# A change to a kernel

A Trainium2 kernel in raw Bass. Each change is traced through the code before it is run; then its result is given, and at the end why.

## The inputs

From the reference program:

~~~python
D_MODEL = 1024
BATCH = 1
SEQ = 1024
DEPTH = 2
N_MIXERS = 2
NSA_HEADS = 16
NSA_KV_GROUPS = 4
NSA_HEAD_DIM = D_MODEL // NSA_HEADS
NSA_HPG = NSA_HEADS // NSA_KV_GROUPS
NSA_KV_W = NSA_KV_GROUPS * NSA_HEAD_DIM
N_BRANCH = 3
CMP_LEN = 32
CMP_STRIDE = 16
CMP_HIDDEN = NSA_HEAD_DIM
SLC_LEN = 64
SLC_TOPN = 8
WINDOW = 512
Q_BLOCK = 128
FORCE_SCORE = 1.0e4
NEG_BIG = -1.0e30
NSA_SPLITS = [NSA_HEADS * NSA_HEAD_DIM + k * NSA_KV_W for k in range(0, 7)]
NSA_IN_W = NSA_HEADS * NSA_HEAD_DIM + 6 * NSA_KV_W + N_BRANCH * NSA_HEADS
SG_WIDTH = 2 * D_MODEL
SG_GROUPS = 16
SG_GROUP_W = SG_WIDTH // SG_GROUPS
SG_CHUNK = 128
FFN_HIDDEN = 2816
CONV_W = 3
EPS = 1e-6
N_NSA_LAYERS = (DEPTH + 1) // 2
N_SG_LAYERS = DEPTH // 2
kernel_name = "nsa_gmlp_interleaved_convffn_trunk"
_drawn_inputs = setup_inputs
def setup_inputs(seed: int = 0) -> dict:
    key = jax.random.key(seed)
    ks = jax.random.split(key, 18)
    nrm = jax.random.normal
    f32 = jnp.float32
    D, E, F, DH = D_MODEL, SG_WIDTH, FFN_HIDDEN, NSA_HEAD_DIM
    return {
        "x": nrm(ks[0], (BATCH, SEQ, D), f32),
        "norm_gains": 1.0 + 0.02 * nrm(ks[1], (DEPTH, 4, D), f32),
        "nsa_w_in": nrm(ks[2], (N_NSA_LAYERS, D, NSA_IN_W), f32) * D ** -0.5,
        "nsa_cmp_pe": 0.1 * nrm(ks[3], (N_NSA_LAYERS, 2, CMP_LEN, DH), f32),
        "nsa_cmp_w1": nrm(ks[4], (N_NSA_LAYERS, 2, CMP_LEN * DH, CMP_HIDDEN), f32) * (CMP_LEN * DH) ** -0.5,
        "nsa_cmp_w2": nrm(ks[5], (N_NSA_LAYERS, 2, CMP_HIDDEN, DH), f32) * CMP_HIDDEN ** -0.5,
        "nsa_w_out": nrm(ks[6], (N_NSA_LAYERS, NSA_HEADS * DH, D), f32) * (NSA_HEADS * DH) ** -0.5,
        "sg_w_in": nrm(ks[7], (N_SG_LAYERS, D, 2 * E), f32) * D ** -0.5,
        "sg_ln_g": 1.0 + 0.02 * nrm(ks[8], (N_SG_LAYERS, E), f32),
        "sg_ln_b": 0.02 * nrm(ks[9], (N_SG_LAYERS, E), f32),
        "sg_w_sp": nrm(ks[10], (N_SG_LAYERS, SG_GROUPS, SG_CHUNK, SG_CHUNK), f32) * SG_CHUNK ** -0.5,
        "sg_b_sp": 1.0 + 0.02 * nrm(ks[11], (N_SG_LAYERS, SG_GROUPS, SG_CHUNK), f32),
        "sg_w_out": nrm(ks[12], (N_SG_LAYERS, E, D), f32) * E ** -0.5,
        "ffn_w_up": nrm(ks[13], (DEPTH, D, 2 * F), f32) * D ** -0.5,
        "ffn_conv_w": nrm(ks[14], (DEPTH, CONV_W, 2 * F), f32) * CONV_W ** -0.5,
        "ffn_conv_b": 0.02 * nrm(ks[15], (DEPTH, 2 * F), f32),
        "ffn_w_down": nrm(ks[16], (DEPTH, F, D), f32) * F ** -0.5,
    }
def setup_inputs(seed=0):
    import zlib
    import numpy as np
    out = dict(_drawn_inputs(seed))
    spreads = {}
    factors = {}
    for name, (base, spread) in spreads.items():
        noise = np.random.default_rng([zlib.crc32(name.encode()), seed]).standard_normal(out[name].shape)
        drawn = base * np.exp(spread * noise) if base else spread * noise
        out[name] = __import__('jax').numpy.asarray(drawn.astype(out[name].dtype))
    for name, factor in factors.items():
        out[name] = (out[name] * factor).astype(out[name].dtype)
    return out
~~~

## The kernel

This version passes the check below. Parts that the changes do not touch are left out, as marked.

~~~python
from contextlib import ExitStack
import concourse.bass as bass
from concourse import mybir
ALU = mybir.AluOpType
ACT = mybir.ActivationFunctionType
AX = mybir.AxisListType
F32 = mybir.dt.float32
F32R = mybir.dt.float32r
BF16 = mybir.dt.bfloat16
P = 128
D = 1024
T = 1024
NT = T // P
KD = D // P
HALF = 512
EPS = 1e-6
HEADS, GROUPS, DH = 16, 4, 64
HPG = HEADS // GROUPS
SCALE = DH ** -0.5
CMP_LEN, CMP_STRIDE = 32, 16
NCMP = (T - CMP_LEN) // CMP_STRIDE + 1
SLC_LEN, TOPN, WINDOW = 64, 8, 512
NSLC = T // SLC_LEN
FIRST_SEL = TOPN * SLC_LEN // P
FORCE, NEG = 1.0e4, -1.0e30
GATES = 3 * HEADS
KVW = GROUPS * DH
F = 2816
KF = F // P
E = 2 * D
KE = E // P
FM_TILES = (HEADS * DH + 4 * KVW) // P
BASE = 16640
CONST_AT, H_AT, Y_AT, WORK = 0, 4, 68, 100
class Chip:
    def __init__(self, nc, ctx):
        self.nc, self.tensors, self.in_stage = nc, {}, []
        self.banks = ctx.enter_context(nc.psum_tensor("banks", [P, 8, HALF], F32))
        self.ident = self.at("ident", CONST_AT, [P, P])
        self.ident_bf = self.at("ident_bf", CONST_AT + 0.5, [P, P], BF16)
        self.causal = self.at("causal", CONST_AT + 0.75, [P, P], BF16)
        self.too_old = self.at("too_old", CONST_AT + 1.0, [P, P], BF16)
        self.eps = self.at("eps", CONST_AT + 1.25, [P, 1])
        self.gates = self.at("gates", CONST_AT + 1.5, [P, NT, GATES])
        self.hT = [self.at(n, H_AT + 32 * j, [P, KD, T], F32R) for j, n in enumerate(("hT_hi", "hT_lo"))]
        self.y = self.at("y", Y_AT, [P, NT, D])
    def semaphore(self, name):
        self.in_stage.append(self.nc.alloc_semaphore(name=name))
        return self.in_stage[-1]
    def end_stage(self):
        self.nc.clear_and_free_semaphores(self.in_stage)
        self.nc.all_engine_barrier()
        self.in_stage = []
    def at(self, name, kb, shape, dt=F32):
        if name not in self.tensors:
            self.tensors[name] = self.nc.alloc_sbuf_tensor_at(name, shape, dt, offset=BASE + int(kb * 1024))
        return self.tensors[name]
def pair(ap):
    return ap.rearrange("p a c -> p (a c)")
def make_constants(nc, chip, pool, filled, cut):
    nc.gpsimd.memset(chip.eps[:], EPS).then_inc(filled, 1)
    for m in (chip.ident, chip.ident_bf, chip.causal, chip.too_old):
        nc.gpsimd.memset(m[:], 0.0).then_inc(filled, 1)
    pool.wait_ge(filled, 5)
    for m in (chip.ident, chip.ident_bf):
        nc.gpsimd.affine_select(out=m[:], in_=m[:], compare_op=ALU.not_equal, fill=1.0, base=0,
                                pattern=[[-1, P]], channel_multiplier=1).then_inc(cut, 1)
    nc.gpsimd.affine_select(out=chip.causal[:], in_=chip.causal[:], compare_op=ALU.is_ge, fill=NEG, base=0,
                            pattern=[[-1, P]], channel_multiplier=1).then_inc(cut, 1)
    nc.gpsimd.affine_select(out=chip.too_old[:], in_=chip.too_old[:], compare_op=ALU.is_gt, fill=NEG, base=0,
                            pattern=[[1, P]], channel_multiplier=-1).then_inc(cut, 1)
    pool.wait_ge(cut, 4)
class Norm:
    PER_LOAD = 2
    def __init__(self, nc, chip, tag, x_in, x_out=None, post_gain=None, pre_gain=None, y_done=None,
                 x_at=WORK, rest_at=WORK + 32, lag=4, coming=(), coming_after=None):
        sem = lambda n: chip.semaphore(f"{tag}_{n}")
        self.nc, self.chip, self.x_in, self.x_out, self.y_done = nc, chip, x_in, x_out, y_done
        self.post_gain, self.pre_gain, self.lag = post_gain, pre_gain, lag
        self.coming, self.coming_after, self.came = coming, coming_after, sem("came")
        self.x_loaded = [sem(f"x_loaded{j}") for j in range(NT // self.PER_LOAD)]
        self.gains_loaded, self.x_stored = sem("gains_loaded"), sem("x_stored")
        self.y_squared, self.y_root, self.y_inverse, self.y_normed = (
            sem("y_squared"), sem("y_root"), sem("y_inverse"), sem("y_normed"))
        self.x_new, self.x_squared, self.x_root, self.x_inverse = (
            sem("x_new"), sem("x_squared"), sem("x_root"), sem("x_inverse"))
        self.x_normed, self.turned, self.hi_done, self.lo_done = (
            sem("x_normed"), sem("turned"), sem("hi_done"), sem("lo_done"))
        self.x = chip.at(f"norm_x_{x_at}", x_at, [P, NT, D])
        self.g_post = chip.at(f"norm_g_post_{rest_at}", rest_at, [P, D])
        self.g_pre = chip.at(f"norm_g_pre_{rest_at}", rest_at + 4, [P, D])
        self.junk = chip.at(f"norm_junk_{rest_at}", rest_at + 8, [P, D], BF16)
        self.stats = chip.at(f"norm_stats_{rest_at}", rest_at + 10, [P, 6, NT])
        self.gains = 16 * ((post_gain is not None) + (pre_gain is not None))
    def stat(self, j, n):
        return self.stats[:, j, n:n + 1]
    def sync(self, sp):
        m = self.PER_LOAD
        if self.post_gain is not None:
            sp.dma_start(self.g_post[:], self.post_gain.broadcast_to([P, D])).then_inc(self.gains_loaded, 16)
        for j in range(NT // m):
            sp.dma_start(self.x[:, m * j:m * j + m, :],
                         self.x_in[m * j * P:m * (j + 1) * P, :].rearrange("(n p) d -> p n d", p=P)).then_inc(self.x_loaded[j], 16)
            if j == 0 and self.pre_gain is not None:
                sp.dma_start(self.g_pre[:], self.pre_gain.broadcast_to([P, D])).then_inc(self.gains_loaded, 16)
        if self.coming_after is None:
            self.fetch_coming(sp)
        if self.x_out is not None:
            for n in range(NT):
                sp.wait_ge(self.x_new, n + 1)
                sp.dma_start(self.x_out[n * P:(n + 1) * P, :], self.x[:, n, :]).then_inc(self.x_stored, 16)
            if self.coming_after is not None:
                sp.wait_ge(*self.coming_after)
                self.fetch_coming(sp)
            sp.wait_ge(self.x_stored, 16 * NT)
        if self.coming:
            sp.wait_ge(self.came, 16 * len(self.coming))
    def fetch_coming(self, sp):
        for buffer, source in self.coming:
            sp.dma_start(buffer, source).then_inc(self.came, 16)
    def scalar(self, act, before=None):
        nc, chip, y, x = self.nc, self.chip, self.chip.y, self.x
        done = [0]
        def root_mean_square(j, source, squared, root, n):
            if done[0]:
                act.wait_ge(*done[1])
            nc.scalar.activation(self.junk[:], source, ACT.Square, accum_out=self.stat(j, n)).then_inc(squared, 1)
            act.wait_ge(squared, n + 1)
            nc.scalar.activation(self.stat(j + 1, n), self.stat(j, n), ACT.Sqrt, bias=chip.eps[:, 0:1],
                                 scale=1.0 / D).then_inc(root, 1)
            done[:] = [1, (squared, n + 1)]
        for s in range(NT + self.lag):
            if before is not None and s < NT:
                before(s)
            if self.post_gain is not None and s < NT:
                if self.y_done is not None:
                    act.wait_ge(self.y_done[0], self.y_done[1] + s + 1)
                root_mean_square(0, y[:, s, :], self.y_squared, self.y_root, s)
            n = s - 2
            if self.pre_gain is not None and 0 <= n < NT:
                if self.post_gain is not None:
                    act.wait_ge(self.x_new, n + 1)
                else:
                    act.wait_ge(self.x_loaded[n // self.PER_LOAD], 16)
                root_mean_square(3, x[:, n, :], self.x_squared, self.x_root, n)
            n = s - self.lag
            if self.pre_gain is not None and 0 <= n < NT:
                act.wait_ge(self.turned, n + 1)
                b = 2 * (n % 2)
                nc.scalar.activation(chip.hT[0][:, :, n * P:(n + 1) * P],
                                     chip.banks[:, b:b + 2, :].rearrange("p a (k t) -> p (a k) t", t=P),
                                     ACT.Copy).then_inc(self.hi_done, 1)
    def gpsimd(self, pool):
        if self.post_gain is None:
            return
        for n in range(NT):
            if n % self.PER_LOAD == 0:
                pool.wait_ge(self.x_loaded[n // self.PER_LOAD], 16)
            pool.wait_ge(self.y_normed, n + 1)
            self.nc.gpsimd.tensor_tensor(self.x[:, n, :], self.x[:, n, :], self.chip.y[:, n, :], ALU.add).then_inc(self.x_new, 1)
    def vector(self, dve, before=None):
        nc, chip, y, x = self.nc, self.chip, self.chip.y, self.x
        hT_hi, hT_lo = chip.hT
        def normed(j, source, root, inverse, gain, done, n):
            dve.wait_ge(root, n + 1)
            nc.vector.reciprocal(self.stat(j + 2, n), self.stat(j + 1, n)).then_inc(inverse, 1)
            dve.wait_ge(inverse, n + 1)
            nc.vector.scalar_tensor_tensor(out=y[:, n, :], in0=source, scalar=self.stat(j + 2, n), in1=gain[:],
                                           op0=ALU.mult, op1=ALU.mult).then_inc(done, 1)
        for s in range(NT + self.lag + 1):
            if before is not None and s < NT:
                before(s)
            if s == 0:
                dve.wait_ge(self.gains_loaded, self.gains)
            if self.post_gain is not None and 0 <= s - 1 < NT:
                normed(0, y[:, s - 1, :], self.y_root, self.y_inverse, self.g_post, self.y_normed, s - 1)
            if self.pre_gain is not None and 0 <= s - 3 < NT:
                normed(3, x[:, s - 3, :], self.x_root, self.x_inverse, self.g_pre, self.x_normed, s - 3)
            n = s - self.lag - 1
            if self.pre_gain is not None and 0 <= n < NT:
                dve.wait_ge(self.hi_done, n + 1)
                b = 2 * (n % 2)
                nc.vector.tensor_tensor(hT_lo[:, :, n * P:(n + 1) * P],
                                        chip.banks[:, b:b + 2, :].rearrange("p a (k t) -> p (a k) t", t=P),
                                        hT_hi[:, :, n * P:(n + 1) * P].bitcast(F32), ALU.subtract).then_inc(self.lo_done, 1)
    def tensor(self, pe):
        if self.pre_gain is None:
            return
        for n in range(NT):
            pe.wait_ge(self.x_normed, n + 1)
            if n >= 2:
                pe.wait_ge(self.lo_done, n - 1)
            for k in range(KD):
                last = self.nc.tensor.transpose(self.chip.banks[:, 2 * (n % 2) + k // 4, (k % 4) * P:(k % 4 + 1) * P],
                                                self.chip.y[:, n, k * P:(k + 1) * P], self.chip.ident[:])
            last.then_inc(self.turned, 1)
def first_norm_stage(nc, chip, ctx, norm, w_fm):
    coming = [(raw[:], w_fm[c].rearrange("p (k c) -> p k c", k=KD)) for c, raw in enumerate(projection_raw(chip))]
    norm = Norm(nc, chip, coming=coming, **norm)
    filled, cut = (chip.semaphore(f"const_{n}") for n in ("filled", "cut"))
    block = ctx.enter_context(nc.Block())
    @block.gpsimd
    def _(pool):
        make_constants(nc, chip, pool, filled, cut)
    @block.sync
    def _(sp):
        norm.sync(sp)
    @block.scalar
    def _(act):
        act.wait_ge(filled, 1)
        norm.scalar(act)
    @block.vector
    def _(dve):
        norm.vector(dve)
    @block.tensor
    def _(pe):
        pe.wait_ge(cut, 4)
        norm.tensor(pe)
def feature_major_product(nc, chip, first_bank, w_hi, w_lo):
    hT_hi, hT_lo = chip.hT
    for k in range(KD):
        for j, (w, h) in enumerate(((w_hi, hT_hi), (w_hi, hT_lo), (w_lo, hT_hi))):
            for half in range(2):
                last = nc.tensor.matmul(chip.banks[:, first_bank + half, :], w[:, k, :],
                                        h[:, k, half * HALF:(half + 1) * HALF],
                                        start=(k == 0 and j == 0), stop=(k == KD - 1 and j == 2))
    return last
# ... lines 228 to 242 left out
def ffn_stage(nc, chip, ctx, tag, w_up, w_down, conv, norm):
    sem = lambda n: chip.semaphore(f"{tag}_{n}")
# ... lines 245 to 367 left out
    def _(dve):
        def fetch_taps(c, n):
            nc.vector.tensor_copy(cur[c][:], cw[:, bass.ds(n, 1), :, :].rearrange("p a s j -> p (a s) j")).then_inc(cur_ready, 1)
        def convolve(c, n):
            dve.wait_ge(cur_ready, n + 1)
            for s in range(2):
                dve.wait_ge(centre[s], n + 1)
                h = pair(up_bank[s])
                nc.vector.scalar_tensor_tensor(out=cg[s][:, 1:T], in0=h[:, 0:T - 1], scalar=cur[c][:, s, 1:2],
                                               in1=cg[s][:, 1:T], op0=ALU.mult, op1=ALU.add).then_inc(conv_step, 1)
                dve.wait_ge(conv_step, n * 2 + (s + 1))
                nc.vector.scalar_tensor_tensor(out=cg[s][:, 2:T], in0=h[:, 0:T - 2], scalar=cur[c][:, s, 0:1],
                                               in1=cg[s][:, 2:T], op0=ALU.mult, op1=ALU.add).then_inc(conv_done[s], 1)
        def gate_value(n):
            dve.wait_ge(gated_ready, n + 1)
            dve.wait_ge(conv_done[1], n + 1)
            nc.vector.tensor_tensor(prod[:], prod[:], cg[1][:], ALU.mult).then_inc(prod_ready, 1)
# ... lines 385 to 412 left out
        norm.vector(dve, before=lambda t: add_down(ROUNDS - 1, t))
# ... lines 414 to 432 left out
def down_product(nc, chip, pe, i, p_hi, p_lo, w_hi, w_lo, prod_split, w_ready, y_free, down_done, a_first=0):
# ... lines 434 to 453 left out
def gmlp_v_stage(nc, chip, ctx, w_v, v_out, w_u, w_sp):
    sem = lambda n: chip.semaphore(f"v_{n}")
# ... lines 456 to 536 left out
    def _(dve):
# ... lines 538 to 541 left out
        def normalise(t):
# ... lines 543 to 545 left out
            nc.vector.tensor_scalar(v[:, t, :], v[:, t, :], mean_var[:, t, 0:1], inv[:, t:t + 1],
                                    ALU.subtract, ALU.mult).then_inc(v_normed, 1)
# ... lines 548 to 582 left out
def gmlp_stage(nc, chip, ctx, w_u, w_down, v_in, ln_g, ln_b, b_sp, norm):
    sem = lambda n: chip.semaphore(f"sg_{n}")
# ... lines 585 to 593 left out
        sem(n) for n in ("ones_set", "rows_loaded", "sums_kept", "spread", "bias_kept"))
# ... lines 595 to 696 left out
    def _(dve):
        def fetch_gain(c, n):
            nc.vector.tensor_copy(cur[c][:], gain[:, bass.ds(n, 1)]).then_inc(cur_ready, 1)
        def combine(c, n):
# ... lines 701 to 704 left out
            nc.vector.scalar_tensor_tensor(
# ... lines 706 to 708 left out
                op0=ALU.mult, op1=ALU.add).then_inc(mix_biased, 1)
            dve.wait_ge(mix_biased, n + 1)
            dve.wait_ge(gelu_done, n + 1)
            nc.vector.tensor_tensor(prod[:], prod[:], u[:], ALU.mult).then_inc(prod_ready, 1)
# ... lines 713 to 735 left out
        norm.vector(dve, before=lambda t: add_down(ROUNDS - 1, t))
# ... lines 737 to 782 left out
def nsa_projection_stage(nc, chip, ctx, nsa, w_fm, w_tok):
    sem = lambda n: chip.semaphore(f"proj_{n}")
    loaded, value_loaded = ([sem(f"{n}_{c}") for c in "ab"] for n in ("loaded", "value_loaded"))
    w_hi_done, w_ready, product_done, kept = sem("w_hi_done"), sem("w_ready"), sem("product_done"), sem("kept")
# ... lines 787 to 815 left out
    def _(act):
# ... lines 817 to 824 left out
        def keep(c, i):
            act.wait_ge(product_done, i * 2 + (c + 1))
            nc.scalar.activation(nsa.qT[:, bass.ds(i * 2 + c, 1), :].rearrange("p a t -> p (a t)"),
                                 pair(chip.banks[:, 2 * c:2 * c + 2, :]), ACT.Copy).then_inc(kept, 1)
        def keep_to_compress(c, i):
# ... lines 830 to 834 left out
            last.then_inc(kept, 1)
        def keep_keys(c, i):
# ... lines 837 to 841 left out
            last.then_inc(kept, 1)
        def keep_values(p, t):
# ... lines 844 to 848 left out
            last.then_inc(kept, 1)
        act.sem_inc(kept, 2)
# ... lines 851 to 881 left out
    def _(pe):
        with pe.Fori(0, ROUNDS) as i:
            for c in range(2):
                pe.wait_ge(w_ready, i * 2 + (c + 1))
                pe.wait_ge(kept, i * 2 + (c + 1))
                feature_major_product(nc, chip, 2 * c, w_hi[c], w_lo[c]).then_inc(product_done, 1)
        for p in range(2):
            pe.wait_ge(value_w_ready, p + 1)
            for t in range(NT):
                if p or t >= 4:
                    pe.wait_ge(kept, 2 + FM_TILES + (t + 1 if p else 0))
# ... lines 893 to 897 left out
def nsa_compressed_stage(nc, chip, ctx, nsa, cmp_pe, cmp_w1, cmp_w2, p_cmp_out):
    sem = lambda n: chip.semaphore(f"cmp_{n}")
    k_loaded, v_loaded, mask_filled, mask_made = (sem(n) for n in ("k_loaded", "v_loaded", "mask_filled", "mask_made"))
    hidden_done, pe_kept, hidden, compressed, kc_ready, vc_hi, vc_ready = (
        sem(n) for n in ("hidden_done", "pe_kept", "hidden", "compressed", "kc_ready", "vc_hi", "vc_ready"))
    scored, biased, topped, expd, masked, inverted, normed, gated = (
        sem(n) for n in ("scored", "biased", "topped", "expd", "masked", "inverted", "normed", "gated"))
# ... lines 905 to 907 left out
        sem(n) for n in ("importance_zeroed", "importance_done", "step", "chosen", "sel_turned", "sel_kept"))
# ... lines 909 to 940 left out
    def _(pool):
# ... lines 942 to 957 left out
        for s, t in enumerate(ORDER):
            view = e[s % RING][:, :, 0:NCMP]
            if t == 0:
                pool.wait_ge(expd, s + 1)
                nc.gpsimd.tensor_tensor(view, view, open_mask[:, :, 0:NCMP].broadcast_to([P, HEADS, NCMP]),
                                        ALU.mult).then_inc(masked, 1)
            pool.wait_ge(inverted, s + 1)
            nc.gpsimd.tensor_tensor(view, view, inv[:, s % RING, :].unsqueeze(2).broadcast_to([P, HEADS, NCMP]),
                                    ALU.mult).then_inc(normed, 1)
# ... lines 967 to 970 left out
            nc.gpsimd.tensor_tensor(pg[s % 2][:, :, 0:NCMP], view, gate.broadcast_to([P, HEADS, NCMP]),
                                    ALU.mult).then_inc(gated, 1)
# ... lines 973 to 1043 left out
    def _(dve):
# ... lines 1045 to 1061 left out
        def shift(s):
# ... lines 1063 to 1068 left out
            for a in range(2):
                last = nc.vector.scalar_tensor_tensor(
# ... lines 1071 to 1073 left out
                    op0=ALU.mult, op1=ALU.add)
# ... lines 1075 to 1090 left out
        def select(batch):
# ... lines 1092 to 1098 left out
            then(nc.vector.tensor_scalar(quads[:, :, :, 3], quads[:, :, :, 3], 0.5, None, ALU.mult))
            then(nc.vector.tensor_tensor(s, s, quads[:, :, :, 3], ALU.add))
            then(nc.vector.tensor_tensor(s[:, :, 1:NSLC], s[:, :, 1:NSLC], quads[:, :, 0:NSLC - 1, 3], ALU.add))
            for m, op in ((forced, ALU.add), (valid, ALU.mult), (invalid_score, ALU.add)):
# ... lines 1103 to 1113 left out
            nc.vector.tensor_scalar(sel[:], sel[:], 1e29, NEG, ALU.is_lt, ALU.mult).then_inc(chosen, 1)
# ... lines 1115 to 1131 left out
def nsa_attention_stage(nc, chip, ctx, nsa, p_cmp_in, oT):
    sem = lambda n: chip.semaphore(f"att_{n}")
    jobs, tiles, TILES = attention_plan()
    JOBS, HEAD_JOBS = len(jobs), len(jobs) * HPG
    PARTS, PART_AT = ((0, 2), (2, 4), (4, NT)), (None, 3, 16)
    need = {2 * first: p for p, (first, _) in enumerate(PARTS)}
    LAG = 2
    q_hi, q_lo, k_hi, k_lo, v_hi, v_lo, group_copied = (
        sem(n) for n in ("q_hi", "q_lo", "k_hi", "k_lo", "v_hi", "v_lo", "group_copied"))
# ... lines 1141 to 1166 left out
        if m < NARROW:
            return max(m - 4, -1)
        return m - 2 if m - 2 >= NARROW else NARROW - 3 + 2 * (m - NARROW)
    def beside(J, h):
        if J == 0 or h == 0:
            return []
        n = len(tiles[J - 1])
        return tiles[J - 1][n * (h - 1) // (HPG - 1):n * h // (HPG - 1)]
    def walk(score, soften, tile):
        made = 0
        for m in range(HEAD_JOBS):
            J, h = divmod(m, HPG)
            while made < min(max(m + 2, min(m + 4, NARROW)), HEAD_JOBS):
                score(*divmod(made, HPG))
                made += 1
            soften(J, h)
            for n, key in beside(J, h):
                tile(J - 1, n, key)
        for n, key in tiles[JOBS - 1]:
            tile(JOBS - 1, n, key)
    def folds_before(J, n):
        branch, i = jobs[J]
        return i - 1 if branch == SLC and i >= 1 and n == tiles[J][0][0] + LAG else None
    def nothing(*_):
        pass
    def heads(g, m):
        return g * HEAD_JOBS + (m + 2)
    def keys(g, n):
        return g * TILES + (n + 2)
    def queries(g, i):
        return g * NT + (i + 2)
    @block.sync
    def _(sp):
        for b in range(2):
            sp.wait_ge(nsa.p_cmp_stored[b], 16 * (NT // 2))
        with sp.Fori(0, GROUPS) as g:
            for i in range(NT):
                before = tiles[2 * (i - 2)][-1][0] if i >= 2 else -1
                sp.wait_ge(turned, keys(g, before))
                sp.dma_start(pc[i % 2][:, :, 0:NCMP], p_cmp_in[i * P:(i + 1) * P, bass.ds(g * HPG, HPG), 0:NCMP]
                             ).then_inc(pc_loaded[i % 2], 16)
    @block.scalar
    def _(act):
        for count in (expd, hi_done, upper_kept):
            act.sem_inc(count, 1)
        with act.Fori(0, GROUPS) as g:
            act.wait_ge(scored, heads(g, -1))
            act.wait_ge(multiplied, keys(g, -1))
            def high_parts(p):
                tokens, tiles_of = slice(PARTS[p][0] * P, PARTS[p][1] * P), slice(*PARTS[p])
                def round_q(a):
                    rows = slice(64 * a, 64 * a + 64)
                    nc.scalar.activation(qS[rows, a:HPG:2, tokens], nsa.qT[rows, bass.ds(g * 2, 2), tokens],
                                         ACT.Copy, scale=SCALE).then_inc(q_hi, 1)
                def round_k():
                    nc.scalar.activation(kS_hi[:, :, tokens], nsa.kT[:, :, bass.ds(g, 1), tokens].rearrange("p b g t -> p b (g t)"),
                                         ACT.Copy).then_inc(k_hi, 1)
                def round_v():
                    for b in range(2):
                        last = nc.scalar.activation(vS[:, b, tiles_of, 0:DH], nsa.v[:, tiles_of, bass.ds(g * DH + b * KVW, DH)], ACT.Copy)
                    last.then_inc(v_hi, 1)
                return [round_k, lambda: round_q(0), lambda: round_q(1), round_v]
            for step in high_parts(0):
                step()
            beside_head = {PART_AT[p] + x: step for p in range(1, len(PARTS)) for x, step in enumerate(high_parts(p))}
            def soften(J, h):
                branch, i = jobs[J]
                m = J * HPG + h
                lo, hi = key_range(branch, i)
                act.wait_ge(maxed, heads(g, m))
                if J >= 2:
                    act.wait_ge(turned, keys(g, tiles[J - 2][-1][0]))
                nc.scalar.activation(prob[branch][:, h, 0:hi - lo], pair(slot(m))[:, 0:hi - lo], ACT.Exp,
                                     bias=negmax[:, m % 8:m % 8 + 1], accum_out=den[:, m % 8:m % 8 + 1]).then_inc(expd, 1)
                if m in beside_head:
                    beside_head[m]()
            def tile(J, n, key):
                rows = P if key is not None else NCMP
                act.wait_ge(turned, keys(g, n))
                act.wait_ge(multiplied, keys(g, max(n - 3, -1)))
                nc.scalar.activation(pT_hi[n % 3][0:rows, :], banks[0:rows, 4 + n % 2, :], ACT.Copy).then_inc(hi_done, 1)
                if folds_before(J, n) is not None:
                    keep_upper(folds_before(J, n))
            def keep_upper(i):
                act.wait_ge(multiplied, keys(g, tiles[2 * i + 1][-1][0]))
                act.wait_ge(folded, queries(g, i - 1))
                nc.scalar.activation(upper, banks[64:P, 6 + i % 2, :], ACT.Copy).then_inc(upper_kept, 1)
            walk(nothing, soften, tile)
            keep_upper(NT - 1)
    @block.gpsimd
    def _(pool):
        pool.sem_inc(scaled, 1)
        with pool.Fori(0, GROUPS) as g:
            def low_k(p):
                tokens = slice(PARTS[p][0] * P, PARTS[p][1] * P)
                pool.wait_ge(k_hi, g * len(PARTS) + (p + 1))
                nc.gpsimd.tensor_tensor(kS_lo[:, :, tokens], nsa.kT[:, :, bass.ds(g, 1), tokens].rearrange("p b g t -> p b (g t)"),
                                        kS_hi[:, :, tokens].bitcast(F32), ALU.subtract).then_inc(k_lo, 1)
            low_k(0)
            pool.wait_ge(group_copied, g * 2 + 2)
            for J, (branch, i) in enumerate(jobs):
                lo, hi = key_range(branch, i)
                for h in range(HPG):
                    m = J * HPG + h
                    pool.wait_ge(inverted, heads(g, m))
                    pool.sem_inc(pool_go, 1)
                    at = prob[branch][:, h, 0:hi - lo]
                    nc.gpsimd.tensor_scalar(at, at, inv[:, m % 8:m % 8 + 1], gates[:, i, h, 1 + branch:2 + branch],
                                            ALU.mult, ALU.mult).then_inc(scaled, 1)
                    if m - 1 in PART_AT:
                        low_k(PART_AT.index(m - 1))
    @block.vector
    def _(dve):
        for count in (maxed, inverted, lo_done, folded):
            dve.sem_inc(count, 1)
        with dve.Fori(0, GROUPS) as g:
            dve.wait_ge(scaled, heads(g, -1))
            nc.vector.tensor_copy(gates[:].rearrange("p t h c -> p t (h c)"),
                                  chip.gates[:, :, bass.ds(g * (3 * HPG), 3 * HPG)]).then_inc(group_copied, 1)
            dve.wait_ge(multiplied, keys(g, -1))
            nc.vector.tensor_copy(vc[:], nsa.vc[:, bass.ds(g, 1), :].rearrange("n g d -> n (g d)").bitcast(F32)).then_inc(group_copied, 1)
            def low_parts(p):
                tokens, tiles_of = slice(PARTS[p][0] * P, PARTS[p][1] * P), slice(*PARTS[p])
                def low_q(a):
                    own, other = slice(64 * a, 64 * a + 64), slice(64 - 64 * a, P - 64 * a)
                    dve.wait_ge(q_hi, (g * len(PARTS) + p) * 2 + (a + 1))
                    nc.vector.scalar_tensor_tensor(
                        out=qS[other, a:HPG:2, tokens], in0=nsa.qT[own, bass.ds(g * 2, 2), tokens], scalar=SCALE,
                        in1=qS[own, a:HPG:2, tokens].bitcast(F32), op0=ALU.mult, op1=ALU.subtract).then_inc(q_lo, 1)
                def low_v():
                    dve.wait_ge(v_hi, g * len(PARTS) + (p + 1))
                    for b in range(2):
                        last = nc.vector.tensor_tensor(vS[:, b, tiles_of, DH:P], nsa.v[:, tiles_of, bass.ds(g * DH + b * KVW, DH)],
                                                       vS[:, b, tiles_of, 0:DH].bitcast(F32), ALU.subtract)
                    last.then_inc(v_lo, 1)
                return [lambda: low_q(0), lambda: low_q(1), low_v]
            for step in low_parts(0):
                step()
            beside_head = {PART_AT[p] + 2 + x: step for p in range(1, len(PARTS)) for x, step in enumerate(low_parts(p))}
            def invert(J, h):
                m = J * HPG + h
                dve.wait_ge(expd, heads(g, m))
                if m >= 8:
                    dve.wait_ge(scaled, heads(g, m - 8))
                nc.vector.reciprocal(inv[:, m % 8:m % 8 + 1], den[:, m % 8:m % 8 + 1]).then_inc(inverted, 1)
                if m in beside_head:
                    beside_head[m]()
            def largest(J, h):
                branch, i = jobs[J]
                m = J * HPG + h
                lo, hi = key_range(branch, i)
                dve.wait_ge(scored, heads(g, m))
                nc.vector.tensor_reduce(negmax[:, m % 8:m % 8 + 1], pair(slot(m))[:, 0:hi - lo], AX.X, ALU.max,
                                        negate=True).then_inc(maxed, 1)
            def tile(J, n, key):
                rows = P if key is not None else NCMP
                dve.wait_ge(hi_done, keys(g, n))
                dve.wait_ge(multiplied, keys(g, max(n - 2, -1)))
                nc.vector.tensor_tensor(pT_lo[n % 2][0:rows, :], banks[0:rows, 4 + n % 2, :],
                                        pT_hi[n % 3][0:rows, :].bitcast(F32), ALU.subtract).then_inc(lo_done, 1)
                if folds_before(J, n) is not None:
                    fold(folds_before(J, n))
            def fold(i):
                dve.wait_ge(upper_kept, queries(g, i))
                for a in range(2):
                    pick = lambda ap: ap.rearrange("d (h q) -> d h q", q=P)[:, a:HPG:2, :]
                    last = nc.vector.tensor_tensor(oT[64 * a:64 * a + 64, bass.ds(g * 2, 2), i * P:(i + 1) * P],
                                                   pick(banks[0:64, 6 + i % 2, :]), pick(upper), ALU.add)
                last.then_inc(folded, 1)
            walk(largest, invert, tile)
            fold(NT - 1)
    @block.tensor
    def _(pe):
        for count in (scored, turned, multiplied):
            pe.sem_inc(count, 1)
        with pe.Fori(0, GROUPS) as g:
            pe.wait_ge(group_copied, g * 2 + 2)
            pending = []
            def score(J, h):
                branch, i = jobs[J]
                m = J * HPG + h
                lo, hi = key_range(branch, i)
                pe.wait_ge(expd, heads(g, slot_user(m)))
                choice = branch == SLC and i >= FIRST_SEL
                if J in need:
                    part = need[J]
                    pe.wait_ge(q_lo, (g * len(PARTS) + part) * 2 + 2)
                    pe.wait_ge(k_lo, g * len(PARTS) + (part + 1))
                    pe.wait_ge(v_lo, g * len(PARTS) + (part + 1))
                q = qS[:, h, i * P:(i + 1) * P]
                for c, at in enumerate(range(lo, hi, HALF)):
                    end = min(at + HALF, hi)
                    out = banks[:, first_bank(m) + c, 0:end - at]
                    diagonal = end == hi
                    oldest = branch == WIN and c == 0 and i >= WINDOW // P
                    nc.tensor.matmul(out, q, kS_hi[:, branch, at:end], start=True, stop=False)
                    last = nc.tensor.matmul(out, q, kS_lo[:, branch, at:end], start=False,
                                            stop=not (diagonal or oldest or choice))
                    if choice and at < i * P:
                        width = min(end, i * P) - at
                        last = nc.tensor.matmul(out[:, 0:width], nsa.selT[:, i * P:(i + 1) * P],
                                                nsa.onehot[:, bass.ds(g, 1), at:at + width].rearrange("r g k -> r (g k)"),
                                                start=False, stop=not diagonal)
                    if oldest:
                        last = nc.tensor.matmul(out[:, 0:P], chip.ident_bf[:], chip.too_old[:], start=False, stop=not diagonal)
                    if diagonal:
                        last = nc.tensor.matmul(out[:, end - at - P:], chip.ident_bf[:], chip.causal[:], start=False, stop=True)
                last.then_inc(scored, 1)
            def values(J, n, key):
                branch, i = jobs[J]
                rows = P if key is not None else NCMP
                if n == tiles[2 * i][0][0]:
                    pe.wait_ge(folded, queries(g, max(i - 2, -1)))
                pe.wait_ge(hi_done, keys(g, n))
                pe.wait_ge(lo_done, keys(g, n))
                v = vS[:, branch, key, :] if key is not None else vc[:]
                out = banks[:, 6 + i % 2, :]
                nc.tensor.matmul(out, v, pT_hi[n % 3][0:rows, :], start=(n == tiles[2 * i][0][0]), stop=False)
                nc.tensor.matmul(out, v, pT_lo[n % 2][0:rows, :], start=False,
                                 stop=(n == tiles[2 * i + 1][-1][0])).then_inc(multiplied, 1)
            def tile(J, n, key):
                branch, i = jobs[J]
                lo, _ = key_range(branch, i)
                rows = P if key is not None else NCMP
                if key is None:
                    pe.wait_ge(pc_loaded[i % 2], g * (8 * NT) + 16 * (i // 2 + 1))
                elif n == tiles[J][0][0]:
                    pe.wait_ge(scaled, heads(g, (J + 1) * HPG - 1))
                pe.wait_ge(lo_done, keys(g, max(n - 2, -1)))
                if key is None:
                    pe.sem_inc(pe_go, 1)
                for h in range(HPG):
                    source = pc[i % 2][:, h, 0:NCMP] if key is None else prob[branch][:, h, key * P - lo:(key + 1) * P - lo]
                    last = nc.tensor.transpose(banks[0:rows, 4 + n % 2, h * P:(h + 1) * P], source, chip.ident[:])
                last.then_inc(turned, 1)
                pending.append((J, n, key))
                if len(pending) > LAG:
                    values(*pending.pop(0))
            walk(score, nothing, tile)
            for tile_left in pending:
                values(*tile_left)
def nsa_output_stage(nc, chip, ctx, oT, w_out, norm):
    sem = lambda n: chip.semaphore(f"out_{n}")
    loaded = [sem(f"loaded{b}") for b in range(2)]
    w_hi_done, w_ready, o_hi_done, o_ready, done, kept = (
        sem(n) for n in ("w_hi_done", "w_ready", "o_hi_done", "o_ready", "done", "kept"))
    o_hi = chip.at("out_o_hi", 100, [P, KD, T], F32R)
    o_lo = chip.at("out_o_lo", 4, [P, KD, T], F32R)
    w_hi = chip.at("out_w_hi", 36, [P, KD, D], F32R)
    w_lo = chip.at("out_w_lo", 164, [P, KD, D], F32R)
    raw = [chip.at(f"out_raw{b}", 196 + 4 * b, [P, D]) for b in range(2)]
    norm = Norm(nc, chip, y_done=(kept, 0), x_at=132, rest_at=196, lag=NT, coming_after=(done, NT), **norm)
    block = ctx.enter_context(nc.Block())
    @block.sync
    def _(sp):
        for k in range(KD):
            if k >= 2:
                sp.wait_ge(w_ready, k - 1)
            sp.dma_start(raw[k % 2][:], w_out[k * P:(k + 1) * P, :]).then_inc(loaded[k % 2], 16)
        sp.wait_ge(w_ready, KD)
        norm.sync(sp)
    @block.scalar
    def _(act):
        for k in range(KD):
            nc.scalar.activation(o_hi[:, k, :], oT[:, k, :], ACT.Copy).then_inc(o_hi_done, 1)
            act.wait_ge(loaded[k % 2], 16 * (k // 2 + 1))
            nc.scalar.activation(w_hi[:, k, :], raw[k % 2][:], ACT.Copy).then_inc(w_hi_done, 1)
        def keep(t):
            act.wait_ge(done, t + 1)
            b = 2 * (t % 4)
            nc.scalar.activation(chip.y[:, t, :], pair(chip.banks[:, b:b + 2, :]), ACT.Copy).then_inc(kept, 1)
        norm.scalar(act, before=keep)
    @block.gpsimd
    def _(pool):
        for k in range(KD):
            pool.wait_ge(w_hi_done, k + 1)
            nc.gpsimd.tensor_tensor(w_lo[:, k, :], raw[k % 2][:], w_hi[:, k, :].bitcast(F32), ALU.subtract).then_inc(w_ready, 1)
        norm.gpsimd(pool)
    @block.vector
    def _(dve):
        for k in range(KD):
            dve.wait_ge(o_hi_done, k + 1)
            nc.vector.tensor_tensor(o_lo[:, k, :], oT[:, k, :], o_hi[:, k, :].bitcast(F32), ALU.subtract).then_inc(o_ready, 1)
        norm.vector(dve)
    @block.tensor
    def _(pe):
        def product(t, k):
            b = 2 * (t % 4)
            for j, (o, w) in enumerate(((o_hi, w_hi), (o_hi, w_lo), (o_lo, w_hi))):
                for half in range(2):
                    last = nc.tensor.matmul(chip.banks[:, b + half, :], o[:, k, t * P:(t + 1) * P],
                                            w[:, k, half * HALF:(half + 1) * HALF],
                                            start=(k == 0 and j == 0), stop=(k == KD - 1 and j == 2))
            if k == KD - 1:
                last.then_inc(done, 1)
        for k in range(KD):
            pe.wait_ge(w_ready, k + 1)
            pe.wait_ge(o_ready, k + 1)
            for t in range(4):
                product(t, k)
        for t in range(4, NT):
            pe.wait_ge(kept, t - 3)
            for k in range(KD):
                product(t, k)
        pe.wait_ge(kept, NT)
        norm.tensor(pe)
def build(nc, a, out):
    scratch = lambda name, shape: nc.dram_tensor(name, shape, F32, kind="Internal").ap()
    x_mid = [scratch(f"x_mid{j}", (T, D)) for j in range(3)]
    p_cmp = scratch("p_cmp", (T, HEADS, 64))
    v_normed = scratch("v_normed", (T, E))
    gain = lambda layer, j: a["norm_gains"][4 * layer + j:4 * layer + j + 1, :]
    with ExitStack() as whole:
        chip = Chip(nc, whole)
        nsa = NsaState(chip)
        oT = chip.at("oT", 4, [P, KD, T])
        def stage(build_stage, *args, **kwargs):
            with ExitStack() as ctx:
                build_stage(nc, chip, ctx, *args, **kwargs)
            chip.end_stage()
        stage(first_norm_stage, dict(tag="norm0", x_in=a["x"], pre_gain=gain(0, 0)), a["nsa_w_fm"])
        stage(nsa_projection_stage, nsa, a["nsa_w_fm"], a["nsa_w_tok"])
        stage(nsa_compressed_stage, nsa, a["cmp_pe"], a["cmp_w1"], a["cmp_w2"], p_cmp)
        stage(nsa_attention_stage, nsa, p_cmp, oT)
        stage(nsa_output_stage, oT, a["nsa_w_out"],
              norm=dict(tag="norm1", x_in=a["x"], x_out=x_mid[0], post_gain=gain(0, 1), pre_gain=gain(0, 2),
                        coming=ffn_coming(chip, a["ffn_w_up"][0])))
        stage(ffn_stage, "ffn0", a["ffn_w_up"][0], a["ffn_w_down"][0], a["ffn_conv"][0],
              norm=dict(tag="norm2", x_in=x_mid[0], x_out=x_mid[1], post_gain=gain(0, 3), pre_gain=gain(1, 0),
                        coming=gmlp_v_coming(chip, a["sg_w_v"])))
        stage(gmlp_v_stage, a["sg_w_v"], v_normed, a["sg_w_u"], a["sg_w_sp"])
        stage(gmlp_stage, a["sg_w_u"], a["sg_w_out"], v_normed, a["sg_ln_g"], a["sg_ln_b"], a["sg_b_sp"],
              norm=dict(tag="norm3", x_in=x_mid[1], x_out=x_mid[2], post_gain=gain(1, 1), pre_gain=gain(1, 2),
                        coming=ffn_coming(chip, a["ffn_w_up"][1])))
        stage(ffn_stage, "ffn1", a["ffn_w_up"][1], a["ffn_w_down"][1], a["ffn_conv"][1],
              norm=dict(tag="norm4", x_in=x_mid[2], x_out=out, post_gain=gain(1, 3)))
def lay_out(i):
    import numpy as np
    i = {k: np.asarray(v) for k, v in i.items()}
    flat = np.ascontiguousarray
    w_in = i["nsa_w_in"][0]
    q, kc, vc, ks, vs, kw, vw, gl = np.split(w_in, [HEADS * DH + k * KVW for k in range(7)], axis=1)
    piece = lambda w: w.reshape(KD, P, -1).transpose(1, 0, 2).reshape(P, -1)
    columns = lambda w: flat(w.reshape(KD, P, -1, P).transpose(2, 1, 0, 3).reshape(-1, P, KD * P))
    rows2 = lambda w: flat(w.reshape(-1, 2, P, D).transpose(0, 2, 1, 3).reshape(-1, P, 2 * D))
    sg_in = i["sg_w_in"][0]
    layers = i["ffn_w_up"].shape[0]
    conv = np.concatenate([i["ffn_conv_w"], i["ffn_conv_b"][:, None]], axis=1)
    return {
        "x": i["x"][0],
        "norm_gains": i["norm_gains"].reshape(-1, D),
        "nsa_w_fm": columns(np.concatenate([q, kc, vc, ks, kw], axis=1)),
        "nsa_w_tok": flat(np.concatenate([piece(vs), piece(np.concatenate([vw, gl], axis=1))], axis=1)),
        "cmp_pe": flat(i["nsa_cmp_pe"][0].reshape(2, CMP_LEN // 2, P).transpose(2, 0, 1)),
        "cmp_w1": flat(i["nsa_cmp_w1"][0].reshape(2, CMP_LEN // 2, P, DH).transpose(0, 2, 1, 3)),
        "cmp_w2": flat(i["nsa_cmp_w2"][0].transpose(1, 0, 2)),
        "nsa_w_out": i["nsa_w_out"][0],
        "sg_w_v": flat(sg_in[:, E:].reshape(4, 2, P, 4, HALF).transpose(3, 0, 2, 1, 4).reshape(16, P, 2 * HALF)),
        "sg_w_u": columns(sg_in[:, :E]),
        "sg_ln_g": flat(i["sg_ln_g"][0].reshape(KE, P).T),
        "sg_ln_b": i["sg_ln_b"][0].reshape(1, E),
        "sg_w_sp": flat(i["sg_w_sp"][0].transpose(2, 0, 1).reshape(P, KE * P)),
        "sg_b_sp": i["sg_b_sp"][0].reshape(1, KE * P),
        "sg_w_out": rows2(i["sg_w_out"][0]),
        "ffn_w_up": flat(i["ffn_w_up"].reshape(layers, KD, P, 2, KF, P).transpose(0, 4, 2, 3, 1, 5).reshape(layers, KF, P, -1)),
        "ffn_w_down": np.stack([rows2(w) for w in i["ffn_w_down"]]),
# ... lines 1533 to 1546 left out
~~~

## The check

Each version is built for the chip and then run in the instruction-level simulator with its race detector on. The run must end, and the outputs must be finite and agree with the reference within bounds. A version can fail by a data race, a semaphore race, a deadlock, NaN or inf, wrong values, a read of memory that it has not written, or a refusal by the build. The simulator fills memory that was never written with NaN and refuses most reads of bytes that still belong to an earlier tile.

## Change 1, to the kernel above

~~~diff
--- before.py
+++ after.py
@@ -72,6 +72,7 @@
     pool.wait_ge(cut, 4)
 class Norm:
     PER_LOAD = 2
+    ON_POOL = (3, 5, 7)
     def __init__(self, nc, chip, tag, x_in, x_out=None, post_gain=None, pre_gain=None, y_done=None,
                  x_at=WORK, rest_at=WORK + 32, lag=4, coming=(), coming_after=None):
         sem = lambda n: chip.semaphore(f"{tag}_{n}")
@@ -80,6 +81,7 @@
         self.coming, self.coming_after, self.came = coming, coming_after, sem("came")
         self.x_loaded = [sem(f"x_loaded{j}") for j in range(NT // self.PER_LOAD)]
         self.gains_loaded, self.x_stored = sem("gains_loaded"), sem("x_stored")
+        self.y_normed_pool = sem("y_normed_pool")
         self.y_squared, self.y_root, self.y_inverse, self.y_normed = (
             sem("y_squared"), sem("y_root"), sem("y_inverse"), sem("y_normed"))
         self.x_new, self.x_squared, self.x_root, self.x_inverse = (
@@ -153,10 +155,18 @@
     def gpsimd(self, pool):
         if self.post_gain is None:
             return
+        pool.wait_ge(self.gains_loaded, self.gains)
         for n in range(NT):
+            if n in self.ON_POOL:
+                at = self.chip.y[:, n, :]
+                pool.wait_ge(self.y_inverse, n + 1)
+                self.nc.gpsimd.scalar_tensor_tensor(out=at, in0=at, scalar=self.stat(2, n), in1=self.g_post[:],
+                                                    op0=ALU.mult, op1=ALU.mult).then_inc(self.y_normed_pool, 1)
+                pool.wait_ge(self.y_normed_pool, self.ON_POOL.index(n) + 1)
+            else:
+                pool.wait_ge(self.y_normed, len([m for m in range(n + 1) if m not in self.ON_POOL]))
             if n % self.PER_LOAD == 0:
                 pool.wait_ge(self.x_loaded[n // self.PER_LOAD], 16)
-            pool.wait_ge(self.y_normed, n + 1)
             self.nc.gpsimd.tensor_tensor(self.x[:, n, :], self.x[:, n, :], self.chip.y[:, n, :], ALU.add).then_inc(self.x_new, 1)
     def vector(self, dve, before=None):
         nc, chip, y, x = self.nc, self.chip, self.chip.y, self.x
@@ -164,6 +174,8 @@
         def normed(j, source, root, inverse, gain, done, n):
             dve.wait_ge(root, n + 1)
             nc.vector.reciprocal(self.stat(j + 2, n), self.stat(j + 1, n)).then_inc(inverse, 1)
+            if j == 0 and n in self.ON_POOL:
+                return
             dve.wait_ge(inverse, n + 1)
             nc.vector.scalar_tensor_tensor(out=y[:, n, :], in0=source, scalar=self.stat(j + 2, n), in1=gain[:],
                                            op0=ALU.mult, op1=ALU.mult).then_inc(done, 1)
~~~

### Trace

1. The diff, hunk by hunk.
 - `ON_POOL = (3, 5, 7)`: a class constant naming three token tiles.
 - `self.y_normed_pool = sem("y_normed_pool")`: one more semaphore per Norm.
 - `gpsimd`: a wait on `gains_loaded`. For n in 3, 5, 7 there is a wait on `y_inverse`, a Pool `scalar_tensor_tensor` over `y[:, n, :]`, and a wait on `y_normed_pool`. For other n there is a recounted wait on `y_normed`. The `x_loaded` wait now follows these.
 - `normed` on Vector: for j == 0 and those n it returns after the reciprocal. Statistics slot 2, `y`, `g_post` and the count of `y_normed` are touched.

2. Do the `y_normed` counts still match? Vector calls `normed(0, ...)` for n = 0 to 7 in order and increments `y_normed` only for 0, 1, 2, 4, 6, giving values 1, 2, 3, 4, 5. Pool waits `len([m for m in range(n + 1) if m not in self.ON_POOL])`: n=0 gives 1, n=1 gives 2, n=2 gives 3, n=4 gives 4, n=6 gives 5. Each wait is met by exactly the product for its own tile. `y_normed_pool` is raised only by Pool, to 1, 2, 3 at n = 3, 5, 7, and `index(n) + 1` gives the same numbers.

3. Does the statistic reach Pool in time? The reciprocal writes `self.stat(j + 2, n)`, which is `stat(2, n)` for j = 0, and carries `.then_inc(inverse, 1)` for every n, before the early return. `y_inverse` is therefore 4 after tile 3, 6 after tile 5 and 8 after tile 7. Pool waits `n + 1` = 4, 6, 8 and reads `stat(2, n)`, the same column. The x path passes `self.x_inverse` with j = 3 and writes `stat(5, n)`, so it neither raises `y_inverse` nor touches slot 2.

4. Can the missing Vector wait on `inverse` leave a race? After reciprocal 3 the Vector queue goes on to `normed(3, x[:, 1, :], ...)` at s = 4, which uses stats 4 and 5 at n = 1, then to tile 4 at s = 5. None reads or writes `stat(2, 3)`. The increments of `y_inverse` all come from one engine, whose queue the Trainium skill's tensor engine page calls strict FIFO, so value 4 cannot be supplied by reciprocal 4 ahead of reciprocal 3. The later Vector wait `y_inverse >= 5` also covers the fourth increment.

5. Does Pool overwrite `y[:, 3, :]` while Scalar still squares it? Scalar waits `squared, n + 1` after the Square and only then issues Sqrt, which raises `root`. Vector waits `root, n + 1` before the reciprocal, and Pool waits for that reciprocal. The chain is Square done, Sqrt done, reciprocal done, Pool product. It also covers whoever wrote `y`: in the output stage `keep` raises `kept`, and Scalar waits `y_done[1] + s + 1` before squaring. In the other stages `before=lambda t: add_down(...)` stands in omitted lines, yet the squaring precedes the normalisation there as well.

6. Does the Vector x path collide with Pool on `y`? `normed(3, x[:, n, :], ...)` writes `y[:, n, :]`. It waits `x_root >= n + 1`; Scalar gets there only after `x_new >= n + 1`, which is the Pool add for the same tile. That add is behind `pool.wait_ge(self.y_normed_pool, ...)`. For n = 3: product, add, Square, Sqrt, reciprocal, overwrite. With tile 7 the same chain holds. In norm4 there is no pre-gain, so nothing overwrites `y`.

7. Read-after-write inside Pool: product n writes `y[:, n, :]`, add n reads it. Both keep each partition in its own core, and a completion wait stands between them anyway. The product runs in place with equal input and output patterns, as the Vector form does with `source` equal to `y`.

8. Is `g_post` loaded before Pool reads it? The new wait asks for `self.gains`: 32 for norms 1, 2 and 3, with two DMAs of 16 each, and 16 for norm4 with only the post gain. These are the full totals, so partial completion of both transfers cannot satisfy the wait. `norm.sync` issues both gain loads before its first wait on `x_new`. norm0 returns before the wait because its post gain is None.

9. Could that early wait close a cycle? In the output stage SP first waits `w_ready, KD`, which Pool raises in its own loop before `norm.gpsimd(pool)`. SP then issues gains and x loads freely. In the ffn and gmlp stages the call position of `norm.gpsimd` is left out, but Pool already needed `x_loaded[0]` there, which belongs to the same run of SP instructions; only the pre-gain load sits just after it, with no wait between.

10. Cross-engine cycle on a middle trip, n = 3: Vector issues reciprocal 3 at s = 4 and first needs `x_root` 4 at s = 6. Scalar squares y tile 3 at s = 3 and needs `x_new` 4 at s = 5. Pool needs only reciprocal 3 and its own adds 0 to 2. For n = 7 Vector issues reciprocal 7 at s = 8 and needs `x_root` 8 at s = 10. With `lag=NT` the loops are longer and the order is unchanged. No cycle.

11. Moved `x_loaded` wait: at n = 2, 4, 6 it still comes before the add. Tiles 3, 5, 7 lie in the pairs already waited for at 2, 4, 6. SP stores `x[:, n, :]` after `x_new`, unchanged.

12. Do prefetches overwrite `g_post` while Pool reads it late? `coming` transfers are not ordered after the Vector product of tile 7 in the old code either, when `coming_after` is None; the buffers' addresses are in omitted lines. In the output stage they wait `done, NT`, which precedes tile 7's normalisation. The region must thus already be disjoint from `g_post`, since the old reader at tile 7 was equally unordered.

13. Stage end: the last `y_inverse` and `y_normed_pool` increments are both waited for by Pool, and SP waits for all `x_new`-dependent stores. One extra semaphore is small against the 256 on the core, of which some are reserved, and freed each stage. Every input and output of the new operation is fp32 in SBUF, with a `[P, 1]` scalar, so the skill's bar on GpSimd in PSUM is not touched. Is the form itself legal on Pool? The printed kernel uses two-operation `tensor_scalar` with pointer scalars and `tensor_tensor` there, but `scalar_tensor_tensor` only on Vector. The Trainium skill does not say whether Pool takes it. This remains an unknown, without a line showing refusal.

14. Weighing: the riskiest new access is the Pool in-place write of `y[:, n, :]`, closed by `pool.wait_ge(self.y_inverse, n + 1)` before it and by the `x_new` chain after it. Counts, values and gains agree. The remaining doubt is a build refusal of the new Pool instruction. A pass is expected.

Verdict before the run: it passes the check (chance of passing: 80 in 100).

### Result

The version was refused by the build.

~~~text
ValueError: I-5805: Engine Pool is invalid for TensorScalarPtr instruction. Must be DVE. A scalar_tensor_tensor runs only on the Vector engine (DVE), and the compiler refuses the program. Use nc.vector.scalar_tensor_tensor
  line 1497, in stage: build_stage(nc, chip, ctx, *args, **kwargs)
  line 1451, in nsa_output_stage: @block.gpsimd
  line 1456, in _: norm.gpsimd(pool)
  line 163, in gpsimd: self.nc.gpsimd.scalar_tensor_tensor(out=at, in0=at, scalar=self.stat(2, n), in1=self.g_post[:],
~~~

## Trying a fix

The build refuses an instruction, not an ordering: the ValueError says that `scalar_tensor_tensor` runs only on the Vector engine. Line 1497 is the stage wrapper, 1451 the Pool block of `nsa_output_stage`, 1456 its `norm.gpsimd(pool)`, and 163 the changed call in `Norm.gpsimd`, first reached at n = 3. Step 13 raised this doubt but left it open. Every other printed `scalar_tensor_tensor` is on `nc.vector`. Going back to Vector would undo the change, so Pool needs forms it already runs: `tensor_scalar` with a `[P, 1]` scalar, then `tensor_tensor` with `g_post`. The second reads what the first wrote, so a completion wait belongs between them. Two increments per tile make the counts 1 to 6: for index k, the waits are 2k + 1 and 2k + 2.

~~~diff
--- before.py
+++ after.py
@@ -161,7 +161,8 @@
                 at = self.chip.y[:, n, :]
                 pool.wait_ge(self.y_inverse, n + 1)
-                self.nc.gpsimd.scalar_tensor_tensor(out=at, in0=at, scalar=self.stat(2, n), in1=self.g_post[:],
-                                                    op0=ALU.mult, op1=ALU.mult).then_inc(self.y_normed_pool, 1)
-                pool.wait_ge(self.y_normed_pool, self.ON_POOL.index(n) + 1)
+                self.nc.gpsimd.tensor_scalar(at, at, self.stat(2, n), None, ALU.mult).then_inc(self.y_normed_pool, 1)
+                pool.wait_ge(self.y_normed_pool, 2 * self.ON_POOL.index(n) + 1)
+                self.nc.gpsimd.tensor_tensor(at, at, self.g_post[:], ALU.mult).then_inc(self.y_normed_pool, 1)
+                pool.wait_ge(self.y_normed_pool, 2 * self.ON_POOL.index(n) + 2)
             else:
                 pool.wait_ge(self.y_normed, len([m for m in range(n + 1) if m not in self.ON_POOL]))
~~~

Both forms stand elsewhere on Pool: two-scalar `tensor_scalar` in attention and `tensor_tensor` in this method. The one-scalar form with None is printed only on Vector, a small risk. The factors are multiplied in the same order, and each in-place step waits for the one before. `y_inverse` rises in Vector order, as `maxed` does in attention without a self-wait. No space is added. What remains is a hidden ordering fault in left-out stages. Chance of passing: 88 in 100.

The patched version passed the check.

The run confirms that Pool accepts the one-scalar `tensor_scalar` and the `tensor_tensor`, and that the counts 1 to 6 and the outputs pass; the patched version was not run on a chip. The patch cures the fault and keeps the product on Pool for tiles 3, 5 and 7. It gives up the single fused instruction: each of those tiles takes one more Pool instruction and one more completion wait.

## Why change 1 failed

The deciding rule comes from the build's message: a `scalar_tensor_tensor` may be issued on the Vector engine alone. Semaphore counts and orderings play no part in the refusal. `first_norm_stage` never calls `norm.gpsimd`, so the output stage is the first to build the call. Before the change, `normed` issued this product on Vector for all eight tiles, and Pool's part of the norm held just the `tensor_tensor` add.

On a chip. The build refuses this version, so no program exists and nothing reaches a chip.

The trace in hindsight. Step 13 met the place and let it go: "This remains an unknown, without a line showing refusal." Pool's two-operation `tensor_scalar` and its `tensor_tensor` do not answer that question, since `scalar_tensor_tensor` is a different instruction. Its use on `nc.vector` alone in the printed lines was the warning before the run, though not proof without the engine rule. The patched version shows what those Pool forms do support: the same product in two instructions.

Step 12 is wrong for the output stage. It says the prefetch waits for `done, NT` and infers that the regions must be disjoint. In `sync`, with `coming_after` set, the loop `sp.wait_ge(self.x_new, n + 1)` first runs through all eight tiles. Pool's last `g_post` read precedes the eighth `x_new`, so the prefetch there is ordered after it. The old reader at tile 7 was ordered before that prefetch too, so for this stage the premise that it was "equally unordered" is false and the inference gives no ground for disjoint regions.

Two smaller statements are false, though no ordering turns on them. Step 8 says that norm0 returns before the new wait, but `first_norm_stage` never calls `norm.gpsimd`. Step 5 says that `before=lambda t: add_down(...)` stands in omitted lines, but that call is printed; the body of `add_down` is what is left out.

The counts in steps 2, 3, 8 and 10 recount correctly for the change as made. The patched version replaces only the `y_normed_pool` counts of step 2.

To carry over. When a change moves an operation from Vector to Pool, check that the exact instruction is allowed on Pool before tracing its semaphores. Pool's use of `tensor_scalar` and `tensor_tensor` does not show that `scalar_tensor_tensor` is legal there.
